# A change to a kernel

A Trainium2 kernel in raw Bass. Each change is traced through the code before it is run; then its result is given, and at the end why.

## The inputs

From the reference program:

~~~python
D_MODEL = 1024
BATCH = 1
SEQ = 512
DEPTH = 1
MLA_HEADS = 8
MLA_NOPE = 64
MLA_ROPE = 32
MLA_QK = MLA_NOPE + MLA_ROPE
MLA_V = 64
Q_LORA = 256
KV_LORA = 128
ROPE_THETA = 10000.0
Q_BLOCK = 128
RWKV_HEADS = 8
RWKV_HEAD = 64
RWKV_WIDTH = RWKV_HEADS * RWKV_HEAD
DECAY_LORA = 64
AAA_LORA = 64
GATE_LORA = 128
RWKV_SLAB = 3 * RWKV_WIDTH + DECAY_LORA + AAA_LORA + GATE_LORA
GN_EPS = 64e-5
IN_SIZES = (Q_LORA, KV_LORA, MLA_ROPE, RWKV_SLAB, D_MODEL, D_MODEL)
D_IN = sum(IN_SIZES)
N_EXPERTS = 32
TOP_K = 4
D_FF = D_MODEL
SWIGLU_LIMIT = 7.0
SWIGLU_ALPHA = 1.702
EXPERT_BLOCK = 128
NORM_EPS = 1e-6
kernel_name = 'hybrid_mla_rwkv7_moe_adaln'
~~~

The reference program's inputs, by name, type and shape:

~~~text
x: float32 [1, 512, 1024]
c: float32 [1, 1024]
positions: int32 [1, 512]
ada_w: float32 [1, 1024, 6144]
ada_b: float32 [1, 6144]
norm_mix_w: float32 [1, 1024]
norm_ffn_w: float32 [1, 1024]
w_in: float32 [1, 1024, 4256]
q_a_norm_w: float32 [1, 256]
w_q_up: float32 [1, 256, 768]
kv_a_norm_w: float32 [1, 128]
w_kv_up: float32 [1, 128, 1024]
q_norm_w: float32 [1, 96]
k_norm_w: float32 [1, 96]
w_o_mla: float32 [1, 512, 1024]
rwkv_mu: float32 [1, 1792]
rwkv_w0: float32 [1, 512]
rwkv_w2: float32 [1, 64, 512]
rwkv_a0: float32 [1, 512]
rwkv_a2: float32 [1, 64, 512]
rwkv_g2: float32 [1, 128, 512]
rwkv_k_k: float32 [1, 512]
rwkv_k_a: float32 [1, 512]
rwkv_r_k: float32 [1, 8, 64]
rwkv_ln_w: float32 [1, 512]
rwkv_ln_b: float32 [1, 512]
rwkv_w_o: float32 [1, 512, 1024]
w_out: float32 [1, 1024, 1024]
w_router: float32 [1, 1024, 32]
b_router: float32 [1, 32]
w_gate_up: float32 [1, 32, 1024, 2048]
b_gate_up: float32 [1, 32, 2048]
w_down: float32 [1, 32, 1024, 1024]
b_down: float32 [1, 32, 1024]
~~~

## The kernel

This version passes the check below. Parts that the changes do not touch are left out, as marked.

~~~python
import math
from contextlib import ExitStack
import concourse.bass as bass
from concourse import mybir
F32 = mybir.dt.float32
F32R = mybir.dt.float32r
I32 = mybir.dt.int32
U32 = mybir.dt.uint32
ALU = mybir.AluOpType
ACT = mybir.ActivationFunctionType
AX_X = mybir.AxisListType.X
P = 128
SEQ, D = 512, 1024
NT, KD = SEQ // P, D // P
HEADS, NOPE, ROPE, DV = 8, 64, 32, 64
QK = NOPE + ROPE
HALF = ROPE // 2
Q_LORA, KV_LORA = 256, 128
WIDTH = 512
# ... lines 20 to 26 left out
N_EXP, TOP_K, D_FF = 32, 4, 1024
# ... lines 28 to 32 left out
JOBS = 64
EMPTY = 2 * SEQ * TOP_K
# ... lines 35 to 45 left out
        self.sem, self.value, self.count = sem, {n: i + 1 for i, n in enumerate(names)}, 0
# ... lines 47 to 51 left out
    def at(self, name):
        return self.sem, self.value[name]
def names(fmt, n):
    return [fmt.format(i) for i in range(n)]
class Space:
    def __init__(self, nc, ctx, a):
        self.nc, self.ctx, self.a = nc, ctx, a
    def sb(self, ctx, **shapes):
        return [ctx.enter_context(self.nc.sbuf_tensor(f"sb_{name}", shape, dt)) for name, (shape, dt) in shapes.items()]
    def sem(self, ctx, name):
        return ctx.enter_context(self.nc.semaphore(name))
    def steps(self, ctx, name, order):
        return Steps(self.sem(ctx, name), order)
# ... lines 65 to 88 left out
PE_K = 4
# ... lines 90 to 93 left out
        (g.stage, g.sig, g.rep, g.ada_b_rows, g.ada_sum, g.mod1, g.xn, g.ss, g.rstd, g.mod1_cols, g.gain, g.ada_last) = g.sb(
            ctx, stage=([N_ROWS, P], F32), sig=([P, KD], F32), rep=([P, PE_K, P], F32),
            ada_b_rows=([P, 4, 512], F32), ada_sum=([P, 2, 512], F32), mod1=([P, 4, 512], F32),
            xn=([P, NT, D], F32), ss=([P, NT], F32), rstd=([P, NT], F32),
            mod1_cols=([P, 2 * KD], F32), gain=([P, KD], F32), ada_last=([P, KD, 512], F32))
# ... lines 99 to 101 left out
        accs, js, ks = range(PE_K, KD), range(4), range(KD)
        vec = g.steps(ctx, "a_vec", ["rows", "cols", "cond"] + names("r{}", PE_K) + [x for j in js for x in [f"a{j}_{k}" for k in accs] + (["rstd"] if j == 2 else [])]
                      + ["mcol", "gain"] + names("h{}", KD)[0::2])
        act = g.steps(ctx, "a_act", ["sig", "sq0", "sq1", "sq2", "sq3", "std", "mod0", "mod1"] + names("xn{}", NT) + ["mod2", "mod3"] + names("h{}", KD)[1::2])
        pe = g.steps(ctx, "a_pe", ["rows"] + [x for j in range(3) for x in (f"k{j}", f"p{j}")] + names("h{}", 6) + ["k3", "p3", "mcol", "h6", "h7"])
        ps = g.ps
        block = ctx.enter_context(nc.Block())
        bank_of = (4, 5, 6, 7, 2, 3, 4, 5)
        unused = g.hT[:, 0:2, :].rearrange("p a n -> p (a n)")
# ... lines 111 to 180 left out
            ve.tensor_copy(g.cols[:, :], ps[0][:, 0:N_ROWS]).then_inc(*vec("cols"))
# ... lines 182 to 262 left out
    for base in (0, -64):
        select(g.eye64[:, :], [[-1, 64]], ALU.not_equal, 1.0, base, 1)
    def copy_chunks(dst, src):
        for at in (slice(0, 64), slice(64, P)):
# ... lines 267 to 329 left out
        vec = g.steps(ctx, "b_vec", ["not_mu", "no_bias"] + late_at["front"] + [x for n in lerps[:10] for x in [n] + late_at.get(n, [])] + names("kk0{}", 4)
                      + [x for i in f4 for x in forms(i) + ({1: ["v0", "v1"], 2: ["v2", "v3"]}.get(i, []))]
                      + names("bv{}", 4))
        block = ctx.enter_context(nc.Block())
        bank = {n: g.ps[j % 8] for j, n in enumerate(outs)}
# ... lines 335 to 364 left out
            def product(name, pairs, cols=SEQ):
                j = outs.index(name)
                if j >= 8:
                    te.wait_ge(*(vec if outs[j - 8] in lerps else act).at(outs[j - 8]))
                for n, (lhsT, rhs) in enumerate(pairs):
                    mm = te.matmul(bank[name][:, 0:cols], lhsT, rhs, start=(n == 0), stop=(n == len(pairs) - 1))
                mm.then_inc(*pe(name))
# ... lines 372 to 529 left out
        (g.tok, g.square) = g.sb(ctx, tok=([P, 2, NT, 4, P], F32), square=([P, 2, SEQ], F32))
# ... lines 531 to 578 left out
        vec = g.steps(ctx, "c_vec", vec_names)
        block = ctx.enter_context(nc.Block())
        ps = g.ps
# ... lines 582 to 824 left out
def phase_mla(nc, g):
    with ExitStack() as ctx:
# ... lines 827 to 836 left out
        prob = g.qk[:, 0, :, :].rearrange("p h n -> p (h n)").rearrange("p (a n) -> p a n", n=SEQ)
# ... lines 838 to 842 left out
        ts, units = range(NT), range(NT * HEADS)
# ... lines 844 to 850 left out
        vec = g.steps(ctx, "d_vec", ["ones", "posf", "ang", "n0", "n1", "n2", "n3"] + [f"r{j}{i}" for j in range(2) for i in range(3)] + ["shift", "cl0", "cl1"]
                      + ["ksq", "kss", "m1", "m2", "vs0", "vs1", "bq", "bk0", "bk1"] + names("tab{}", 4) + names("kc{}", 4) + ["kd0", "kd1", "sv", "kr"]
                      + [x for t in ts for x in [f"{n}{t}" for n in ("red", "c1_", "s2_", "c2_", "s1_", "o1_", "o2_", "rk", "k0_", "k1_", "kr_")]
                         + ([f"tq{t - 1}0", f"tq{t - 1}1", f"fr{t - 1}", f"fs{t - 1}"] if t else []) + [f"rq{t}"]] + ["tq30", "tq31", "fr3", "fs3"]
                      + [x for u in units for x in ([f"ov{u - 3}"] if u >= 3 else []) + [f"mx{u}", f"ng{u}"] + ([f"rs{u - 1}"] if u else []) + ([f"md{late_after[u - 1]}"] if u - 1 in late_after else [])] + [f"rs{len(units) - 1}", f"ov{len(units) - 3}", f"ov{len(units) - 2}", f"ov{len(units) - 1}"])
# ... lines 856 to 867 left out
        ps = g.ps
# ... lines 869 to 968 left out
            po.tensor_tensor(mod_row[:, 2, :], mod_row[:, 2, :], ffn_row, ALU.mult).then_inc(*pool("g1"))
            po.wait_ge(*pool.at("g1"))
            po.tensor_tensor(mod_row[:, 2, :], mod_row[:, 2, :], ffn_row, ALU.add).then_inc(*pool("g2"))
# ... lines 972 to 1045 left out
        def _(ve):
# ... lines 1047 to 1050 left out
            by_token = lambda x, n: x.unsqueeze(2).broadcast_to([P, NT, n])
# ... lines 1052 to 1168 left out
def phase_output(nc, g):
    with ExitStack() as ctx:
        piece = ([P, 2, KD, 256], F32R)
        whole = ([P, KD, SEQ], F32R)
        (g.g_hi, g.g_lo, g.l_hi, g.l_lo, g.gated) = g.sb(ctx, g_hi=piece, g_lo=piece, l_hi=whole, l_lo=whole, gated=([P, 2, 512], F32))
        merged, sig_b = (buf[:, :, :].rearrange("p a (b n) -> p (a b) n", n=SEQ) for buf in (g.x, g.mod))
        ks, ts = range(KD), range(NT)
        rows_in, cols_in, gain_done = (g.sem(ctx, n) for n in ("rows_back", "mod_cols_in", "gain_done"))
        tiles = [f"{x}{i}" for x in ("oa", "ob", "ga", "gb") for i in ks] + [f"w{t}{n}" for n in range(4) for t in ts]
        pieces = [(GA + i // 2, i % 2) for i in range(4)] + [(GB + i // 2, i % 2) for i in range(4)] + [(WOUT + i // 2, i % 2) for i in range(4)]
        through = [f"g{x}{2 * i + 1}" for x in "ab" for i in range(4)] + [f"w3{n}" for n in range(4)]
# ... lines 1180 to 1191 stand in the diff
        @block.sync
        def _(sp):
# ... lines 1194 to 1200 left out
            sp.dma_start(g.x[:, :, :], g.a["x"][0].rearrange("(t p) d -> p t d", p=P)).then_inc(rows_in, 16)
# ... lines 1202 to 1214 stand in the diff
                te.wait_ge(*chunk_loaded(g, o))
                for i in ks:
                    product(f"o{x}{i}", [(slot(g, o)[:, k, P * i:P * i + P], src[:, k, :]) for k in range(FT)])
            for x in "ab":
                for i in ks:
                    n = 4 * (x == "b") + i // 2
                    te.wait_ge(*vec.at(f"p{n}"))
                    at = slice(P * (i % 2), P * (i % 2) + P)
# ... lines 1223 to 1235 stand in the diff
        @block.gpsimd
        def _(po):
            po.wait_ge(cols_in, 32)
            po.tensor_tensor(g.w_gain[:, :, :], g.w_router[:, :, :], g.mod_cols[:, 1, :].unsqueeze(2).broadcast_to([P, KD, N_EXP]), ALU.mult).then_inc(gain_done, 1)
        @block.scalar
        def _(sc):
            def split_hi(n):
                sc.wait_ge(*chunk_loaded(g, pieces[n][0]))
                if n >= 2:
                    sc.wait_ge(*pe.at(through[n - 2]))
                sc.copy(g.g_hi[:, n % 2, :, :], piece_of(n)).then_inc(*act(f"p{n}"))
            def sigmoid(x, i):
                sc.wait_ge(*pe.at(f"{x}{i}"))
                if i >= 2:
                    sc.wait_ge(*vec.at(f"{x}{i - 2}"))
                elif x == "gb":
                    sc.wait_ge(*vec.at(f"ga{i + 6}"))
                sc.activation(g.gated[:, i % 2, :], bank[f"{x}{i}"][:, :], ACT.Sigmoid).then_inc(*act(f"{x}{i}"))
# ... lines 1254 to 1256 left out
            def merged_hi(i):
                sc.wait_ge(*vec.at(f"m{i}"))
                if i == 0:
                    sc.wait_ge(*pe.at("gb7"))
                sc.copy(g.l_hi[:, i, :], merged[:, i, :]).then_inc(*act(f"m{i}"))
            for i in range(2):
                sc.copy(g.l_hi[:, 4 * i:4 * i + 4, :], g.hT[:, 4 * i:4 * i + 4, :]).then_inc(*act(f"hT{i}"))
# ... lines 1264 to 1268 left out
            split_hi(1)
            for i in range(4):
# ... lines 1271 to 1282 stand in the diff
        def _(ve):
            def split_lo(n):
                ve.wait_ge(*act.at(f"p{n}"))
                ve.tensor_tensor(g.g_lo[:, n % 2, :, :], piece_of(n), g.g_hi[:, n % 2, :, :].bitcast(F32), ALU.subtract).then_inc(*vec(f"p{n}"))
            for i in range(2):
                at = slice(4 * i, 4 * i + 4)
                ve.wait_ge(*act.at(f"hT{i}"))
                ve.tensor_tensor(g.l_lo[:, at, :], g.hT[:, at, :], g.l_hi[:, at, :].bitcast(F32), ALU.subtract).then_inc(*vec(f"hT{i}"))
# ... lines 1291 to 1293 left out
            def gate(x, dst, i):
# ... lines 1295 to 1297 left out
            def merged_lo(i):
                ve.wait_ge(*act.at(f"m{i}"))
                ve.tensor_tensor(g.l_lo[:, i, :], merged[:, i, :], g.l_hi[:, i, :].bitcast(F32), ALU.subtract).then_inc(*vec(f"s{i}"))
# ... lines 1301 to 1306 left out
            for i in range(4):
                gate("ga", merged, 2 * i)
# ... lines 1309 to 1321 stand in the diff
                    name, at = f"w{t}{n}", slice(256 * n, 256 * n + 256)
# ... lines 1323 to 1325 left out
                    ve.tensor_tensor(g.gated[:, 0, 0:256], bank[name][:, 0:256], g.mod[:, 0, at], ALU.mult).then_inc(*vec(name))
# ... lines 1327 to 1330 left out
class Turns:
    def __init__(self, sem, order):
        self.sem, self.place, self.n, self.done = sem, {s: i + 1 for i, s in enumerate(order)}, len(order), 0
        assert len(self.place) == self.n
    def __call__(self, name):
        self.done += 1
        assert self.place[name] == self.done, (name, self.place[name], self.done)
        return self.sem, 1
    def credit(self):
        return self.sem, self.n
    def at(self, name, turn):
        return self.sem, self.n * turn + (self.n + self.place[name])
    def before(self, name, turn):
        return self.sem, self.n * turn + self.place[name]
# ... lines 1345 to 1351 stand in the diff
    if what < 2 * GU:
# ... lines 1353 to 1357 left out
CHUNK_AT = list(range(2, 10)) + [0, 1, 10, 11]
# ... lines 1359 to 1367 stand in the diff
        h2 = area[:, 0:NT * D].rearrange("p (t d) -> p t d", t=NT)
        xT = area[:, NT * D:2 * NT * D].rearrange("p (k n) -> p k n", k=KD)
        (g.bias_raw, g.route_rows, g.top_i, g.slot_i, g.job_i, g.in_slot, g.in_job) = g.sb(ctx, bias_raw=([P, 2 * D_FF], F32), route_rows=([P, NT * D], F32), top_i=([P, NT, 8], U32), slot_i=([P, NT * TOP_K], I32), job_i=([P, NT * TOP_K], I32),
             in_slot=([P, NT * TOP_K, P], F32R), in_job=([P, NT * TOP_K, JOBS], F32R))
# ... lines 1372 to 1375 left out
        chosen = rows[:, 1024:1536].rearrange("p (t k e) -> p t k e", t=NT, k=TOP_K)
        placed = rows[:, 1536:2048].rearrange("p (t k e) -> p t k e", t=NT, k=TOP_K)
        mask = rows[:, 2048:2304].rearrange("p (t a e) -> p t a e", t=NT, a=2)
        weight = rows[:, 2304:2432].rearrange("p (t e) -> p t e", t=NT)
        logits = rows[:, 2432:2560].rearrange("p (t e) -> p t e", t=NT)
        rank = rows[:, 2560:2688].rearrange("p (t e) -> p t e", t=NT)
        base = rows[:, 2688:2720]
        ss, rstd = rows[:, 2720:2724], rows[:, 2724:2728]
        top = rows[:, 2728:2760].rearrange("p (t k) -> p t k", t=NT)
        idx = rows[:, 2760:2776].rearrange("p (t k) -> p t k", t=NT)
        neg, total, inv = rows[:, 2776:2780], rows[:, 2780:2784], rows[:, 2784:2788]
        ex = rows[:, 2788:2804].rearrange("p (t k) -> p t k", t=NT)
        place, slot_f, job_f = (rows[:, 2804 + 16 * i:2820 + 16 * i] for i in range(3))
        c_row, logitsT = rows[0:1, 2868:2900], rows[0:N_EXP, 3072:3584]
# ... lines 1390 to 1416 stand in the diff
            first = sp.value_load(g.table[0:1, 1:2], min_val=0, max_val=N_EXP - 1)
            for i, p in enumerate(FIRST):
                load_weights(g, sp, p, i, first)
            for p in range(4):
# ... lines 1421 to 1440 stand in the diff
            for t in ts:
                if t:
                    sc.wait_ge(*act.at(f"sq{t - 1}"))
                sc.activation(square, g.x[:, t, :], ACT.Square, accum_out=ss[:, t:t + 1]).then_inc(*act(f"sq{t}"))
            sc.wait_ge(*act.at("sq3"))
            sc.activation(rstd, ss, ACT.Sqrt, bias=g.eps[:, 0:1], scale=1.0 / D).then_inc(*act("std"))
            for k in ks[4:]:
# ... lines 1448 to 1458 stand in the diff
                for t in ts:
                    mm = te.transpose(ps[k][:, P * t:P * t + P], g.x[:, t, P * k:P * k + P], g.ident[:, :])
# ... lines 1461 to 1483 left out
            def rank(t):
# ... lines 1485 to 1500 left out
            te.matmul(ps[6][0:1, 0:64], g.iota_part[0:N_EXP, 0:1], g.job_of[0:N_EXP, :], start=True, stop=True).then_inc(*pe("table"))
            te.matmul(ps[5][0:1, 64:128], g.ones[0:N_EXP, 0:1], block_sum[0:N_EXP, 0:64], start=True, stop=True).then_inc(*pe("total"))
# ... lines 1503 to 1505 left out
            mm.then_inc(*pe("tok"))
            te.wait_ge(*vec.at("weight"))
# ... lines 1508 to 1518 stand in the diff
            ve.wait_ge(*pe.at("c"))
# ... lines 1520 to 1527 stand in the diff
            then(ve.tensor_tensor(logits, ps[3][:, 0:N_EXP * NT].rearrange("p (t e) -> p t e", t=NT),
                                  rstd.unsqueeze(2).broadcast_to([P, NT, N_EXP]), ALU.mult), "lg0")
            then(ve.tensor_tensor(logits, ps[2][:, 0:N_EXP].unsqueeze(1).broadcast_to([P, NT, N_EXP]), logits, ALU.add), "lg")
# ... lines 1531 to 1548 left out
            then(ve.tensor_tensor(g.prob[:, :, :], ex, inv.unsqueeze(2).broadcast_to([P, NT, TOP_K]), ALU.mult), "prob")
# ... lines 1550 to 1555 left out
            then(ve.tensor_copy(job_end, ps[5][0:64, 0:64]), "js")
            jobs = g.iota_row[0:64, 0:JOBS]
# ... lines 1558 to 1560 left out
            ve.tensor_tensor(g.job_of[0:64, :], oh_lt, job_end, ALU.mult).then_inc(*vec("table"))
            ve.wait_ge(*pe.at("base"))
            then(ve.tensor_scalar(base, ps[7][:, 0:N_EXP], float(P), None, ALU.mult), "base")
            ve.wait_ge(*pe.at("rank"))
            then(ve.tensor_tensor(rank, ps[1][:, 0:N_EXP * NT].rearrange("p (t e) -> p t e", t=NT), base.unsqueeze(1).broadcast_to([P, NT, N_EXP]), ALU.add), "rank")
            then(ve.tensor_tensor(placed, choice, rank.unsqueeze(2).broadcast_to([P, NT, TOP_K, N_EXP]), ALU.mult), "placed")
            then(ve.tensor_reduce(place.rearrange("p (t k) -> p t k", t=NT), placed, AX_X, ALU.add), "place")
            then(ve.tensor_copy(g.place_i[:, :], place), "place_i")
# ... lines 1569 to 1572 left out
            units = NT * TOP_K
            ve.tensor_tensor(g.in_slot[:, :, :], g.iota_row[:, :].unsqueeze(1).broadcast_to([P, units, P]), slot_f.unsqueeze(2).broadcast_to([P, units, P]),
                             ALU.is_equal).then_inc(*vec("in_slot"))
            then(ve.tensor_tensor(in_job, g.iota_row[:, 0:JOBS].unsqueeze(1).broadcast_to([P, units, JOBS]), job_f.unsqueeze(2).broadcast_to([P, units, JOBS]),
                                  ALU.is_equal), "in_job")
            goal = g.goal[:, :, :].rearrange("p t k -> p (t k)")
            ve.tensor_tensor(g.in_job[:, :, :], in_job, goal.unsqueeze(2).broadcast_to([P, units, JOBS]), ALU.mult).then_inc(*vec("in_tok"))
            ve.wait_ge(*pe.at("table"))
# ... lines 1581 to 1601 stand in the diff
        pair = ([P, KD, P], F32R)
        (g.e_hi, g.e_lo, g.x_hi, g.x_lo, g.a_hi, g.a_lo, g.row, g.tick, g.bias_pick) = g.sb(ctx, e_hi=([P, PARTS, 4, 512], F32R), e_lo=([P, PARTS, 4, 512], F32R), x_hi=pair, x_lo=pair, a_hi=pair, a_lo=pair,
             row=([P, 1], I32), tick=([P, 2], F32), bias_pick=([P, P], F32R))
        ts = range(NT)
        act_out = g.mod[:, 0, :]
        gated_c, up_c = (g.mod[:, 1, 512 * i:512 * i + 512].rearrange("p (a n) -> p a n", a=2) for i in range(2))
        ps = g.ps
# ... lines 1609 to 1628 stand in the diff
            return eng.value_load(g.table[0:1, 0:1], min_val=MIN_JOBS, max_val=MAX_JOBS)
# ... lines 1630 to 1633 left out
        def is_split(p, turn):
# ... lines 1635 to 1645 stand in the diff
            with sp.Fori(0, jobs) as turn:
                e = sp.value_load(g.table[0:1, bass.ds(turn + 1, 1)], min_val=0, max_val=N_EXP - 1)
# ... lines 1648 to 1650 left out
                    load_weights(g, sp, p, CHUNK_AT[p], after if p in (8, 9) else e)
# ... lines 1652 to 1662 stand in the diff
            sp.wait_ge(out_done, 16 * NT)
        @block.tensor
        def _(te):
# ... lines 1666 to 1669 left out
            def product(p, what, out, hi, lo):
                if what < 2 * GU:
                    k0, first, last = 4 * (what % 2), what % 2 == 0, what % 2 == 1
                else:
                    k0, first, last = 4 * ((what - 8) // 2), what < 10, what >= 10
                if first and what < 2 * GU:
                    te.matmul(out, g.bias_pick[:, :], g.bias[:, 256 * what:256 * what + 512], start=True, stop=False)
                for k in range(4):
                    w_hi, w_lo = g.e_hi[:, p % PARTS, k, :], g.e_lo[:, p % PARTS, k, :]
                    te.matmul(out, hi[:, k0 + k, :], w_hi, start=(first and k == 0 and what >= 2 * GU), stop=False)
                    te.matmul(out, hi[:, k0 + k, :], w_lo, start=False, stop=False)
                    mm = te.matmul(out, lo[:, k0 + k, :], w_hi, start=False, stop=(last and k == 3))
                return mm
# ... lines 1683 to 1692 left out
            jobs = job_count(te)
# ... lines 1694 to 1702 left out
            with te.Fori(0, jobs) as turn:
# ... lines 1704 to 1732 left out
                te.wait_ge(*vec.at("xl1", turn))
                gate_up(9, turn)
                te.wait_ge(*vec.at("tl3", turn))
                down(10, turn)
                down(11, turn)
            te.wait_ge(*vec.before("ac0", jobs))
            te.wait_ge(*act.before("y0", jobs))
# ... lines 1740 to 1752 stand in the diff
            def hi_part(p):
# ... lines 1754 to 1756 left out
            def gated(n):
# ... lines 1758 to 1764 stand in the diff
                hi_part(p).then_inc(*first_act(f"g{i}"))
                sc.wait_ge(*first_pe.at(f"xt{i}"))
                features_hi(i, 6 + i).then_inc(*first_act(f"xh{i}"))
            for p in range(3):
                sc.wait_ge(raw_in[p], 16)
# ... lines 1770 to 1776 stand in the diff
                def hi(p):
# ... lines 1778 to 1785 left out
                def gate(n, p):
# ... lines 1787 to 1815 left out
                hi(0)
# ... lines 1817 to 1823 stand in the diff
            store(1).then_inc(*last_act("y1"))
        @block.gpsimd
        def _(po):
            def tick(i):
                po.tensor_tensor(g.tick[:, i:i + 1], g.ones[:, 0:1], g.ones[:, 0:1], ALU.mult).then_inc(ticked, 1)
            jobs = job_count(po)
            po.wait_ge(*first_pe.at("xt1"))
            gather_rows(g, po, g.row_of[:, 1:2])
            with po.Fori(0, jobs) as turn:
                po.wait_ge(*act.at("y1", turn))
# ... lines 1834 to 1846 stand in the diff
                return ve.tensor_scalar(g.bias_pick[:, :], g.ones[:, :], g.job_of[:, job], None, ALU.mult)
# ... lines 1848 to 1850 left out
            def split(p):
                return ve.tensor_tensor(g.e_lo[:, p % PARTS, :, :], raw(p), g.e_hi[:, p % PARTS, :, :].bitcast(F32), ALU.subtract).then_inc(split_done[p % PARTS], 1)
            def ups(n):
                both = ps[n][:, :].rearrange("p (n a) -> p n a", a=2)
# ... lines 1855 to 1857 left out
            def activated(n):
# ... lines 1859 to 1864 stand in the diff
                ve.wait_ge(*first_act.at(f"g{i}"))
                split(p)
                ve.wait_ge(*first_act.at(f"xh{i}"))
                features_lo(i, 6 + i).then_inc(*first_vec(f"xl{i}"))
# ... lines 1869 to 1875 left out
            with ve.Fori(0, jobs) as turn:
# ... lines 1877 to 1879 left out
                def activation(n):
                    ve.wait_ge(*act.at(f"gc{n}", turn))
                    clipped(n).then_inc(*vec(f"uc{n}"))
                    ve.wait_ge(*vec.at(f"uc{n}", turn))
                    activated(n).then_inc(*vec(f"ac{n}"))
# ... lines 1885 to 1910 left out
                turned_lo(3, 7)
# ... lines 1912 to 1937 stand in the diff
    with ExitStack() as ctx:
# ... lines 1939 to 1946 left out
        g.ps = [ctx.enter_context(nc.psum_tensor(f"bank{i}", [P, 512], F32)) for i in range(8)]
# ... lines 1948 to 1953 left out
        with ExitStack() as mixer:
            (g.ring, g.cond, g.hT, g.eye64, g.gram_mask, g.causal, g.chunk_mask, g.level_mask, g.by_head, g.from_head, g.qk_w, g.freq, g.pos,
             g.w_lo, g.w_g) = g.sb(
# ... lines 1957 to 1959 left out
                w_lo=([P, WIDTH], F32), w_g=([P, WIDTH], F32))
# ... lines 1961 to 1968 left out
            (g.oT,) = g.sb(mixer, oT=([P, FT, SEQ], F32))
# ... lines 1970 to 1985 stand in the diff
_INS = ["x", "c", "positions", "ada_w", "ada_b", "norm_mix_w", "norm_ffn_w", "w_in",
# ... lines 1987 to 2004 left out
~~~

## The check

Each version is built for the chip and then run in the instruction-level simulator with its race detector on. The run must end, and the outputs must be finite and agree with the reference within bounds. A version can fail by a data race, a semaphore race, a deadlock, NaN or inf, wrong values, a read of memory that it has not written, or a refusal by the build. The simulator fills memory that was never written with NaN and refuses most reads of bytes that still belong to an earlier tile.

## Change 1, to the kernel above

~~~diff
--- before.py
+++ after.py
@@ -1180,12 +1180,12 @@
         pe = g.steps(ctx, "e_pe", tiles)
         act = g.steps(ctx, "e_act", names("hT{}", 2) + names("oa{}", 4) + ["p0"] + names("oa{}", 8)[4:] + ["p1"]
                       + [x for i in range(4) for x in (f"ga{2 * i}", f"ga{2 * i + 1}", f"p{i + 2}")]
-                      + [x for i in range(4) for x in (f"gb{2 * i}", f"gb{2 * i + 1}", f"p{i + 6}")]
-                      + names("m{}", 8) + ["p10", "p11"])
-        both = [x for i in ks for x in ((f"gb{i}", f"m{i}") + ((f"p{6 + i // 2}",) if i % 2 else ()))]
+                      + [x for i in range(3) for x in (f"gb{2 * i}", f"gb{2 * i + 1}", f"p{i + 6}")]
+                      + ["gb6", "m0", "gb7"] + names("m{}", 8)[1:] + ["p9", "p10", "p11"])
+        both = [x for i in ks[:-1] for x in ((f"gb{i}", f"m{i}") + ((f"p{6 + i // 2}",) if i % 2 else ()))] + ["s0", "gb7", "m7"]
         evens = [x for n in range(4) for t in ts for x in ([f"w{t}{n}", f"x_w{t}{n}"] + ([f"p{n + 9}"] if t == 0 and n in (1, 2) else []))]
         vec = g.steps(ctx, "e_vec", names("hT{}", 2) + names("ob{}", 4) + ["p0"] + names("ob{}", 8)[4:] + ["p1"]
-                      + [x for i in range(4) for x in (f"ga{2 * i}", f"ga{2 * i + 1}", f"p{i + 2}")] + both + names("s{}", 8) + evens)
+                      + [x for i in range(4) for x in (f"ga{2 * i}", f"ga{2 * i + 1}", f"p{i + 2}")] + both + names("s{}", 8)[1:] + ["p9"] + evens)
         block = ctx.enter_context(nc.Block())
         bank = {n: g.ps[j % 8] for j, n in enumerate(tiles)}
         reader = {n: (act if n[0] == "g" or n[:2] == "oa" else vec) for n in tiles}
@@ -1202,13 +1202,14 @@
             sp.dma_start(g.mod[:, :, :], g.mod_rows.partition_broadcast(P).rearrange("p a r n -> p (a r) n")).then_inc(rows_in, 16)
         @block.tensor
         def _(te):
-            def product(name, pairs, cols=SEQ, first=False):
+            def freed(name):
+                j = tiles.index(name)
+                te.wait_ge(*reader[tiles[j - 8]].at(tiles[j - 8]))
+            def product(name, pairs, cols=SEQ):
                 j = tiles.index(name)
                 if j >= 8:
                     te.wait_ge(*reader[tiles[j - 8]].at(tiles[j - 8]))
                 for n, (lhsT, rhs) in enumerate(pairs):
-                    if first and n % 3 == 0:
-                        te.wait_ge(*vec.at(f"s{n // 3}"))
                     mm = te.matmul(bank[name][:, 0:cols], lhsT, rhs, start=(n == 0), stop=(n == len(pairs) - 1))
                 mm.then_inc(*pe(name))
             for x, o, src in (("a", OA, g.oT), ("b", OB, g.yT)):
@@ -1223,13 +1224,29 @@
                     w_hi, w_lo = g.g_hi[:, n % 2, :, at], g.g_lo[:, n % 2, :, at]
                     product(f"g{x}{i}", [y for k in ks for y in ((w_hi[:, k, :], g.l_hi[:, k, :]), (w_hi[:, k, :], g.l_lo[:, k, :]),
                                                                  (w_lo[:, k, :], g.l_hi[:, k, :]))])
-            for n in range(4):
+            te.wait_ge(*vec.at("p8"))
+            for t in ts:
+                freed(f"w{t}0")
+            for k in ks:
+                w_hi, w_lo = g.g_hi[:, 0, k, :], g.g_lo[:, 0, k, :]
+                te.wait_ge(*act.at(f"m{k}"))
+                for t in ts:
+                    at = slice(P * t, P * t + P)
+                    te.matmul(bank[f"w{t}0"][:, 0:256], g.l_hi[:, k, at], w_hi, start=(k == 0), stop=False)
+                    te.matmul(bank[f"w{t}0"][:, 0:256], g.l_hi[:, k, at], w_lo, start=False, stop=False)
+                te.wait_ge(*vec.at(f"s{k}"))
+                for t in ts:
+                    at = slice(P * t, P * t + P)
+                    mm = te.matmul(bank[f"w{t}0"][:, 0:256], g.l_lo[:, k, at], w_hi, start=False, stop=(k == KD - 1))
+                    if k == KD - 1:
+                        mm.then_inc(*pe(f"w{t}0"))
+            for n in range(1, 4):
                 te.wait_ge(*vec.at(f"p{8 + n}"))
                 w_hi, w_lo = g.g_hi[:, n % 2, :, :], g.g_lo[:, n % 2, :, :]
                 for t in ts:
                     at = slice(P * t, P * t + P)
                     product(f"w{t}{n}", [y for k in ks for y in ((g.l_hi[:, k, at], w_hi[:, k, :]), (g.l_hi[:, k, at], w_lo[:, k, :]),
-                                                                 (g.l_lo[:, k, at], w_hi[:, k, :]))], 256, n == 0 and t == 0)
+                                                                 (g.l_lo[:, k, at], w_hi[:, k, :]))], 256)
         def piece_of(n):
             chunk, half = pieces[n]
             return slot(g, chunk)[:, :, 256 * half:256 * half + 256]
@@ -1271,12 +1288,16 @@
                 sigmoid("ga", 2 * i)
                 sigmoid("ga", 2 * i + 1)
                 split_hi(i + 2)
-            for i in range(4):
+            for i in range(3):
                 sigmoid("gb", 2 * i)
                 sigmoid("gb", 2 * i + 1)
                 split_hi(i + 6)
-            for i in ks:
+            sigmoid("gb", 6)
+            merged_hi(0)
+            sigmoid("gb", 7)
+            for i in ks[1:]:
                 merged_hi(i)
+            split_hi(9)
             split_hi(10)
             split_hi(11)
         @block.vector
@@ -1309,13 +1330,16 @@
                 gate("ga", merged, 2 * i + 1)
                 split_lo(i + 2)
             for i in ks:
+                if i == KD - 1:
+                    merged_lo(0)
                 gate("gb", sig_b, i)
                 ve.wait_ge(*vec.at(f"gb{i}"))
                 ve.tensor_tensor(merged[:, i, :], merged[:, i, :], sig_b[:, i, :], ALU.add).then_inc(*vec(f"m{i}"))
-                if i % 2:
+                if i % 2 and i < KD - 1:
                     split_lo(6 + i // 2)
-            for i in ks:
+            for i in ks[1:]:
                 merged_lo(i)
+            split_lo(9)
             ve.wait_ge(rows_in, 32)
             for n in range(4):
                 for t in ts:
@@ -1345,7 +1369,6 @@
 N_POS, RAW, PARTS = 12, 6, 4
 GU = 4
 FIRST = (10, 11)
-PE_BACK = 3
 def raw_slot(g, p):
     return g.w_raw[:, p % RAW, :].rearrange("p (k n) -> p k n", k=4)
 def load_weights(g, sp, p, what, e):
@@ -1359,9 +1382,9 @@
 def gather_rows(g, po, at):
     po.indirect_dma_start(out=g.x_slot[:, :], out_offset=None, in_=g.h2_rows[:, :], in_offset=bass.IndirectOffsetOnAxis(ap=at, axis=0),
                           bounds_check=SEQ - 1, oob_is_err=False).then_inc(g.x_in, 16)
-def scatter_rows(g, po, sem):
-    po.indirect_dma_start(out=g.y_rows[:, :], out_offset=bass.IndirectOffsetOnAxis(ap=g.goal_now[:, 0:1], axis=0), in_=g.y[:, :], in_offset=None,
-                          bounds_check=SEQ * TOP_K + P - 1, oob_is_err=False).then_inc(sem, 16)
+def add_rows(g, po, sem):
+    po.indirect_dma_start(out=g.y_rows[:, :], out_offset=bass.IndirectOffsetOnAxis(ap=g.row_now[:, 0:1], axis=0), in_=g.y[:, :], in_offset=None,
+                          bounds_check=SEQ + P - 1, oob_is_err=False, compute_op=ALU.add).then_inc(sem, 16)
 def phase_route(nc, g):
     with ExitStack() as ctx:
         area = g.w_raw[:, :, :].rearrange("p a n -> p (a n)")
@@ -1390,27 +1413,29 @@
         in_job = rows[:, 3072:4096].rearrange("p (u j) -> p u j", j=JOBS)
         square = g.mod[:, 0, :]
         ts, ks = range(NT), range(KD)
-        pe = g.steps(ctx, "f_pe", names("h{}", KD) + ["c", "cb", "lgT", "lg", "count", "js", "base", "rank", "table", "total", "tok", "wT"])
-        act = g.steps(ctx, "f_act", names("sq{}", NT) + ["std"] + names("h{}", KD)[4:] + names("xr{}", NT)[1:] + names("ex{}", NT))
-        vec = g.steps(ctx, "f_vec", names("h{}", KD)[:4] + ["c", "rstd", "g0", "s0", "lgT", "lg0", "lg"]
+        pe = g.steps(ctx, "f_pe", names("h{}", KD) + ["c", "cb", "lgT", "lg", "count", "js", "base", "rank", "table", "total", "tok", "wT", "prob_of"])
+        act = g.steps(ctx, "f_act", names("sq{}", NT) + ["std"] + names("h{}", KD)[4:] + ["xr2", "xr3"] + names("ex{}", NT) + ["bias_hi"])
+        vec = g.steps(ctx, "f_vec", ["g0"] + names("h{}", KD)[:4] + ["c", "rstd", "s0", "s1", "lgT", "lg0", "lg"]
                       + names("max{}", NT) + names("mi{}", NT) + ["idx", "neg", "choice", "mask", "mask2",
                          "later2a", "later2b", "inv", "prob", "counts", "b0", "b1", "b2", "b3", "js", "jg", "je", "lt", "table",
                          "base", "rank", "placed", "place", "place_i", "slot_i", "job_i", "slot_f", "job_f", "in_slot", "in_job", "in_tok",
-                         "tab", "nb", "goal", "tok", "bias_up", "bias_hi", "bias_lo", "chosen", "weight", "wT"] + [f"d{t}{k}" for t in ts for k in range(PE_BACK)])
-        pool = g.steps(ctx, "f_pool", ["bias", "job_of", "x_slot", "spare"] + [f"{x}{t}" for t in range(1, NT) for x in "gs"])
+                         "tab", "nb", "bias_up", "chosen", "weight", "goal", "tok", "in_prob", "bias_lo", "wT", "prob_of"])
+        pool = g.steps(ctx, "f_pool", ["g1", "g2", "g3", "bias", "s2", "s3", "job_of", "x_slot", "spare"])
         bias_in = g.sem(ctx, "bias_in")
         block = ctx.enter_context(nc.Block())
         ps = g.ps
         @block.sync
         def _(sp):
-            sp.wait_ge(*pool.at("bias"))
             for i in range(2):
                 at = slice(N_EXP * i, N_EXP * i + N_EXP)
                 sp.dma_start(g.bias_raw[at, :], g.a["b_gate_up"][0]).then_inc(bias_in, 16)
             sp.dma_start(g.b_down[:, :], g.a["b_down"][0]).then_inc(bias_in, 16)
             for t in ts:
-                sp.wait_ge(*(pool if t else vec).at(f"s{t}"))
+                sp.wait_ge(*(pool if t >= 2 else vec).at(f"s{t}"))
                 sp.dma_start(g.h2_rows[P * t:P * t + P, :], h2[:, t, :]).then_inc(g.h2_out, 16)
+            sp.wait_ge(*pool.at("x_slot"))
+            for t in range(NT + 1):
+                sp.dma_start(g.y_rows[P * t:P * t + P, :], g.x_slot[:, :]).then_inc(g.zeroed, 16)
             sp.wait_ge(*vec.at("tab"))
             sp.wait_ge(*pe.at("lgT"))
             sp.wait_ge(g.h2_out, 16 * NT)
@@ -1421,20 +1446,24 @@
                 load_weights(g, sp, p, CHUNK_AT[p], first)
         @block.gpsimd
         def _(po):
+            for t in ts[1:]:
+                po.tensor_tensor(h2[:, t, :], g.x[:, t, :], g.mod[:, 2, :], ALU.mult).then_inc(*pool(f"g{t}"))
+            po.wait_ge(*pool.at("g3"))
             po.memset(g.bias_raw[64:P, :], 0.0).then_inc(*pool("bias"))
+            po.wait_ge(*pool.at("bias"))
+            for t in ts[2:]:
+                po.wait_ge(*act.at(f"xr{t}"))
+                po.tensor_tensor(h2[:, t, :], h2[:, t, :], g.mod[:, 1, :], ALU.add).then_inc(*pool(f"s{t}"))
+            po.wait_ge(*pool.at("s3"))
             po.memset(g.job_of[64:P, :], 0.0).then_inc(*pool("job_of"))
             po.wait_ge(*pool.at("job_of"))
             po.memset(g.x_slot[:, :], 0.0).then_inc(*pool("x_slot"))
             po.wait_ge(*pool.at("x_slot"))
-            po.iota(g.goal_now[:, :], [[1, 1]], base=SEQ * TOP_K, channel_multiplier=1).then_inc(*pool("spare"))
+            po.iota(g.row_now[:, :], [[1, 1]], base=SEQ, channel_multiplier=1).then_inc(*pool("spare"))
             po.wait_ge(*pool.at("spare"))
-            for t in ts[1:]:
-                po.wait_ge(*act.at(f"xr{t}"))
-                po.tensor_tensor(h2[:, t, :], h2[:, t, :], g.mod[:, 2, :], ALU.mult).then_inc(*pool(f"g{t}"))
-                po.wait_ge(*pool.at(f"g{t}"))
-                po.tensor_tensor(h2[:, t, :], h2[:, t, :], g.mod[:, 1, :], ALU.add).then_inc(*pool(f"s{t}"))
             po.wait_ge(g.h2_out, 16 * NT)
             po.wait_ge(*vec.at("tok"))
+            po.wait_ge(g.zeroed, 16 * (NT + 1))
             gather_rows(g, po, g.row_of[:, 0:1])
         @block.scalar
         def _(sc):
@@ -1448,11 +1477,14 @@
                 sc.wait_ge(*pe.at(f"h{k}"))
                 sc.copy(xT[:, k, :], ps[k][:, :]).then_inc(*act(f"h{k}"))
             sc.wait_ge(*vec.at("rstd"))
-            for t in ts[1:]:
-                sc.activation(h2[:, t, :], g.x[:, t, :], ACT.Copy, scale=rstd[:, t:t + 1]).then_inc(*act(f"xr{t}"))
+            for t in ts[2:]:
+                sc.wait_ge(*pool.at(f"g{t}"))
+                sc.activation(h2[:, t, :], h2[:, t, :], ACT.Copy, scale=rstd[:, t:t + 1]).then_inc(*act(f"xr{t}"))
             sc.wait_ge(*vec.at("neg"))
             for t in ts:
                 sc.activation(ex[:, t, :], top[:, t, 0:TOP_K], ACT.Exp, bias=neg[:, t:t + 1], accum_out=total[:, t:t + 1]).then_inc(*act(f"ex{t}"))
+            sc.wait_ge(*vec.at("bias_up"))
+            sc.copy(g.bias[:, :], g.bias_raw[:, :]).then_inc(*act("bias_hi"))
         @block.tensor
         def _(te):
             def features(k):
@@ -1508,11 +1540,16 @@
             for t in ts:
                 mm = te.transpose(ps[3][0:N_EXP, P * t:P * t + P], weight[:, t, :], g.ident[:, :])
             mm.then_inc(*pe("wT"))
+            te.wait_ge(*vec.at("in_prob"))
+            for u in range(NT * TOP_K):
+                mm = te.matmul(ps[0][:, JOBS:2 * JOBS], g.in_slot[:, u, :].bitcast(F32), in_job[:, u, :], start=(u == 0), stop=(u == NT * TOP_K - 1))
+            mm.then_inc(*pe("prob_of"))
         @block.vector
         def _(ve):
             def then(ins, name):
                 ins.then_inc(*vec(name))
                 ve.wait_ge(*vec.at(name))
+            ve.tensor_tensor(h2[:, 0, :], g.x[:, 0, :], g.mod[:, 2, :], ALU.mult).then_inc(*vec("g0"))
             for k in ks[:4]:
                 ve.wait_ge(*pe.at(f"h{k}"))
                 ve.tensor_copy(xT[:, k, :], ps[k][:, :]).then_inc(*vec(f"h{k}"))
@@ -1520,8 +1557,10 @@
             ve.tensor_tensor(c_row, ps[1][0:1, 0:N_EXP], g.b_router[0:1, :], ALU.add).then_inc(*vec("c"))
             ve.wait_ge(*act.at("std"))
             then(ve.reciprocal(rstd, rstd), "rstd")
-            then(ve.scalar_tensor_tensor(h2[:, 0, :], g.x[:, 0, :], rstd[:, 0:1], g.mod[:, 2, :], ALU.mult, ALU.mult), "g0")
-            ve.tensor_tensor(h2[:, 0, :], h2[:, 0, :], g.mod[:, 1, :], ALU.add).then_inc(*vec("s0"))
+            for t in range(2):
+                if t:
+                    ve.wait_ge(*pool.at("g1"))
+                ve.scalar_tensor_tensor(h2[:, t, :], h2[:, t, :], rstd[:, t:t + 1], g.mod[:, 1, :], ALU.mult, ALU.add).then_inc(*vec(f"s{t}"))
             ve.wait_ge(*pe.at("lgT"))
             ve.tensor_copy(logitsT, ps[0][0:N_EXP, :]).then_inc(*vec("lgT"))
             ve.wait_ge(*pe.at("lg"))
@@ -1581,21 +1620,23 @@
             ve.tensor_copy(g.table[0:1, 1:1 + JOBS], ps[6][0:1, 0:JOBS]).then_inc(*vec("tab"))
             ve.wait_ge(*pe.at("total"))
             ve.tensor_copy(g.table[0:1, 0:1], ps[5][0:1, 64:65]).then_inc(*vec("nb"))
-            ve.wait_ge(*pe.at("tok"))
-            then(ve.tensor_scalar(g.goal_of[:, :], ps[0][:, 0:JOBS], float(EMPTY), None, ALU.add), "goal")
-            ve.tensor_scalar(g.row_of[:, :], g.goal_of[:, :], 2, None, ALU.logical_shift_right).then_inc(*vec("tok"))
             ve.wait_ge(bias_in, 16 * 3)
+            ve.wait_ge(*pool.at("bias"))
             up = g.bias_raw[:, :].rearrange("p (n a) -> p n a", a=2)[:, :, 1]
-            then(ve.tensor_scalar(up, up, 1.0, None, ALU.add), "bias_up")
-            then(ve.tensor_copy(g.bias[:, :], g.bias_raw[:, :]), "bias_hi")
-            ve.tensor_tensor(g.bias[N_EXP:2 * N_EXP, :], g.bias_raw[N_EXP:2 * N_EXP, :], g.bias[N_EXP:2 * N_EXP, :].bitcast(F32), ALU.subtract).then_inc(*vec("bias_lo"))
+            ve.tensor_scalar(up, up, 1.0, None, ALU.add).then_inc(*vec("bias_up"))
             then(ve.tensor_tensor(chosen, choice, wide(g.prob[:, :, :]), ALU.mult), "chosen")
             ve.tensor_reduce(weight, chosen.rearrange("p t k e -> p t e k"), AX_X, ALU.add).then_inc(*vec("weight"))
+            ve.wait_ge(*pe.at("tok"))
+            then(ve.tensor_scalar(g.row_of[:, :], ps[0][:, 0:JOBS], float(EMPTY), None, ALU.add), "goal")
+            ve.tensor_scalar(g.row_of[:, :], g.row_of[:, :], 2, None, ALU.logical_shift_right).then_inc(*vec("tok"))
+            share = g.prob[:, :, :].rearrange("p t k -> p (t k)")
+            ve.tensor_tensor(in_job, in_job, share.unsqueeze(2).broadcast_to([P, units, JOBS]), ALU.mult).then_inc(*vec("in_prob"))
+            ve.wait_ge(*act.at("bias_hi"))
+            ve.tensor_tensor(g.bias[N_EXP:2 * N_EXP, :], g.bias_raw[N_EXP:2 * N_EXP, :], g.bias[N_EXP:2 * N_EXP, :].bitcast(F32), ALU.subtract).then_inc(*vec("bias_lo"))
             ve.wait_ge(*pe.at("wT"))
             ve.tensor_copy(g.wT[:, :], ps[3][0:N_EXP, :]).then_inc(*vec("wT"))
-            for t in ts:
-                for k in range(PE_BACK):
-                    ve.tensor_scalar(g.diag[:, t, k, :], g.ident[:, :], g.prob[:, t, k:k + 1], None, ALU.mult).then_inc(*vec(f"d{t}{k}"))
+            ve.wait_ge(*pe.at("prob_of"))
+            ve.tensor_copy(g.prob_of[:, :], ps[0][:, JOBS:2 * JOBS]).then_inc(*vec("prob_of"))
 GATED_MAX = ALPHA * LIMIT / (1.0 + math.exp(-ALPHA * LIMIT))
 def phase_experts(nc, g):
     with ExitStack() as ctx:
@@ -1609,20 +1650,20 @@
         pe = Turns(g.sem(ctx, "m_pe"), ["w0", "tr0", "w1", "w2", "w3", "tr1", "w4", "xt0", "w5", "tr2", "w6", "xt1", "w7", "tr3", "w8", "w9", "w10", "w11"])
         act = Turns(g.sem(ctx, "m_act"), ["y1", "h3", "th0", "h4", "gc1", "h5", "h6", "th1", "gc2", "h7", "xh0", "h8", "th2", "gc3", "h9", "xh1", "h10",
                                           "th3", "h11", "h0", "gc0", "h1", "y0", "h2"])
-        vec = Turns(g.sem(ctx, "m_vec"), ["tl0", "uc1", "ac1", "tl1", "uc2", "ac2", "xl0", "bp", "tl2", "uc3", "ac3", "xl1", "tl3", "goal",
+        vec = Turns(g.sem(ctx, "m_vec"), ["tl0", "uc1", "ac1", "tl1", "uc2", "ac2", "xl0", "bp", "tl2", "uc3", "ac3", "xl1", "tl3", "share", "goal",
                                           "uc0", "ac0"])
         split_done = [g.sem(ctx, f"split_done{i}") for i in range(PARTS)]
         raw_in = g.raw_in
-        row_ready, all_stored, last_goal = g.sem(ctx, "row_ready"), g.sem(ctx, "all_stored"), g.sem(ctx, "last_goal")
+        row_ready, last_stored, last_goal = g.sem(ctx, "row_ready"), g.sem(ctx, "last_stored"), g.sem(ctx, "last_goal")
         ticked = g.sem(ctx, "ticked")
         x_in, y_out = g.x_in, g.sem(ctx, "y_out")
         first_pe = g.steps(ctx, "first_pe", ["y", "xt0", "xt1", "g0"])
         first_act = g.steps(ctx, "first_act", ["g0", "xh0", "g1", "xh1", "h0", "h1", "h2"])
-        first_vec = g.steps(ctx, "first_vec", ["y", "bp", "xl0", "xl1", "uc0"])
+        first_vec = g.steps(ctx, "first_vec", ["y", "share", "bp", "xl0", "xl1", "uc0"])
         last_act = g.steps(ctx, "last_act", ["y1"])
         last_pe = g.steps(ctx, "last_pe", names("t{}", NT))
-        last_vec = g.steps(ctx, "last_vec", [f"{x}{t}" for t in ts for x in ("sum", "gate", "out")])
-        back_in = [[g.sem(ctx, f"back_in{t}{h}") for h in range(2)] for t in ts]
+        last_vec = g.steps(ctx, "last_vec", [f"{x}{t}" for t in ts for x in ("gb", "xb")] + [f"{x}{t}" for t in ts for x in ("gate", "out")])
+        back_in = [g.sem(ctx, f"back_in{t}") for t in ts]
         out_done = g.sem(ctx, "out_done")
         block = ctx.enter_context(nc.Block())
         def job_count(eng):
@@ -1635,11 +1676,8 @@
             return split_done[p % PARTS], 3 * turn + (p // PARTS + 1 + (1 if p % PARTS >= 2 else 0))
         def is_split_before(p, turn):
             return split_done[p % PARTS], 3 * turn + 1
-        def back(t, k):
-            part = (g.e_hi, g.e_lo)[t // 2][:, 2 * (t % 2) + k // 2, :, :].rearrange("p k n -> p (k n)")
-            return part[:, D * (k % 2):D * (k % 2) + D].bitcast(F32)
-        def back_pair(t, h):
-            return (g.e_hi, g.e_lo)[t // 2][:, 2 * (t % 2) + h, :, :].rearrange("p k n -> p (k n)").bitcast(F32)
+        def back(t):
+            return g.e_hi[:, t, 0:2, :].rearrange("p k n -> p (k n)").bitcast(F32)
         @block.sync
         def _(sp):
             jobs = job_count(sp)
@@ -1652,11 +1690,9 @@
                 for p in range(4):
                     sp.wait_ge(*is_split(p - RAW + N_POS, turn))
                     load_weights(g, sp, p, CHUNK_AT[p], after)
-            sp.wait_ge(all_stored, 1)
-            by_token = g.y_rows[0:SEQ * TOP_K, :].rearrange("(t p k) n -> t p (k n)", p=P, k=TOP_K)
+            sp.wait_ge(last_stored, 16)
             for t in ts:
-                for h in range(2):
-                    sp.dma_start(back_pair(t, h), by_token[t][:, 2 * D * h:2 * D * h + 2 * D]).then_inc(back_in[t][h], 16)
+                sp.dma_start(back(t), g.y_rows[P * t:P * t + P, :]).then_inc(back_in[t], 16)
             for t in ts:
                 sp.wait_ge(*last_vec.at(f"out{t}"))
                 sp.dma_start(g.out[0, P * t:P * t + P, :], g.x[:, t, :]).then_inc(out_done, 16)
@@ -1740,13 +1776,7 @@
             te.wait_ge(*last_act.at("y1"))
             for t in ts:
                 for n in range(2):
-                    te.matmul(ps[2 * t + n][:, :], g.wT[:, P * t:P * t + P], g.b_down[:, 512 * n:512 * n + 512], start=True, stop=False)
-            for t in ts:
-                for k in range(PE_BACK):
-                    if k % 2 == 0:
-                        te.wait_ge(back_in[t][k // 2], 16)
-                    for n in range(2):
-                        mm = te.matmul(ps[2 * t + n][:, :], g.diag[:, t, k, :], back(t, k)[:, 512 * n:512 * n + 512], start=False, stop=(k == PE_BACK - 1))
+                    mm = te.matmul(ps[2 * t + n][:, :], g.wT[:, P * t:P * t + P], g.b_down[:, 512 * n:512 * n + 512], start=True, stop=True)
                 mm.then_inc(*last_pe(f"t{t}"))
         @block.scalar
         def _(sc):
@@ -1758,7 +1788,7 @@
                 gate = ps[n][:, :].rearrange("p (n a) -> p n a", a=2)[:, :, 0]
                 return sc.activation(gated_c[:, n % 2, :], gate, ACT.Silu, scale=ALPHA)
             def store(n):
-                return sc.copy(g.y[:, 512 * n:512 * n + 512], ps[4 + n][:, :])
+                return sc.activation(g.y[:, 512 * n:512 * n + 512], ps[4 + n][:, :], ACT.Copy, scale=g.prob_now[:, 0:1])
             jobs = job_count(sc)
             for i, p in enumerate(FIRST):
                 sc.wait_ge(raw_in[p % RAW], 16)
@@ -1770,7 +1800,7 @@
                 if p == 2:
                     sc.wait_ge(*first_pe.at("g0"))
                 hi_part(p).then_inc(*first_act(f"h{p}"))
-            sc.wait_ge(*first_vec.at("y"))
+            sc.wait_ge(*first_vec.at("share"))
             sc.wait_ge(*pe.credit())
             gated(0).then_inc(*act.credit())
             with sc.Fori(0, jobs) as turn:
@@ -1817,7 +1847,7 @@
                 gate(0, 9)
                 hi(1)
                 sc.wait_ge(*pe.at("w10", turn))
-                sc.wait_ge(y_out, 16 * turn + 16)
+                sc.wait_ge(*vec.at("goal", turn))
                 store(0).then_inc(*act("y0"))
                 hi(2)
             sc.wait_ge(*pe.before("w11", jobs))
@@ -1834,13 +1864,13 @@
                 po.wait_ge(*vec.before("goal", turn))
                 po.wait_ge(ticked, 2 * turn + 1)
                 tick(0)
-                scatter_rows(g, po, y_out)
+                add_rows(g, po, y_out)
                 po.wait_ge(row_ready, turn + 1)
                 tick(1)
                 gather_rows(g, po, g.row[:, 0:1])
             po.wait_ge(*last_act.at("y1"))
             po.wait_ge(last_goal, 1)
-            scatter_rows(g, po, y_out)
+            add_rows(g, po, last_stored)
         @block.vector
         def _(ve):
             def bias_pick(job):
@@ -1859,6 +1889,7 @@
                 return ve.scalar_tensor_tensor(act_out[:, 256 * n:256 * n + 256], gated_c[:, n % 2, :], GATED_MAX, up_c[:, n % 2, :], ALU.min, ALU.mult)
             jobs = job_count(ve)
             ve.memset(g.y[:, 0:512], 0.0).then_inc(*first_vec("y"))
+            ve.memset(g.prob_now[:, :], 0.0).then_inc(*first_vec("share"))
             ve.memset(g.unused[:, 2:3], 0.0).then_inc(ticked, 1)
             bias_pick(slice(0, 1)).then_inc(*first_vec("bp"))
             for i, p in enumerate(FIRST):
@@ -1912,26 +1943,28 @@
                 ve.wait_ge(*pe.at("xt1", turn))
                 ve.tensor_scalar(g.row[:, :], g.row_of[:, bass.ds(turn + 2, 1)], 0, None, ALU.add).then_inc(row_ready, 1)
                 ve.wait_ge(y_out, 16 * turn + 16)
-                ve.tensor_scalar(g.goal_now[:, :], g.goal_of[:, bass.ds(turn, 1)], 0, None, ALU.add).then_inc(*vec("goal"))
+                ve.tensor_scalar(g.prob_now[:, :], g.prob_of[:, bass.ds(turn, 1)], 0, None, ALU.add).then_inc(*vec("share"))
+                ve.tensor_scalar(g.row_now[:, :], g.row_of[:, bass.ds(turn, 1)], 0, None, ALU.add).then_inc(*vec("goal"))
                 lo(10)
                 lo(11)
                 activation(0)
                 lo(0)
                 lo(1)
             ve.memset(g.unused[:, 1:2], 0.0).then_inc(last_goal, 1)
-            ve.wait_ge(y_out, 16 * jobs + 16)
-            ve.memset(g.unused[:, 0:1], 0.0).then_inc(all_stored, 1)
             for t in ts:
                 ve.wait_ge(*last_pe.at(f"t{t}"))
-                for k in range(PE_BACK, TOP_K):
-                    if k == PE_BACK:
-                        ve.wait_ge(back_in[t][k // 2], 16)
-                    for n in range(2):
-                        at = slice(512 * n, 512 * n + 512)
-                        mm = ve.scalar_tensor_tensor(g.mod[:, t % 3, at], back(t, k)[:, at], g.prob[:, t, k:k + 1], ps[2 * t + n][:, :], ALU.mult, ALU.add)
-                mm.then_inc(*last_vec(f"sum{t}"))
-                ve.wait_ge(*last_vec.at(f"sum{t}"))
-                ve.tensor_tensor(g.mod[:, t % 3, :], g.mod[:, t % 3, :], g.mod[:, 3, :], ALU.mult).then_inc(*last_vec(f"gate{t}"))
+                if t >= 3:
+                    ve.wait_ge(*last_vec.at(f"xb{t - 3}"))
+                for n in range(2):
+                    at = slice(512 * n, 512 * n + 512)
+                    mm = ve.tensor_tensor(g.mod[:, t % 3, at], ps[2 * t + n][:, :], g.mod[:, 3, at], ALU.mult)
+                mm.then_inc(*last_vec(f"gb{t}"))
+                ve.wait_ge(*last_vec.at(f"gb{t}"))
+                ve.tensor_tensor(g.x[:, t, :], g.x[:, t, :], g.mod[:, t % 3, :], ALU.add).then_inc(*last_vec(f"xb{t}"))
+            for t in ts:
+                ve.wait_ge(back_in[t], 16)
+                ve.wait_ge(*last_vec.at(f"out{t - 3}" if t >= 3 else "xb3"))
+                ve.tensor_tensor(g.mod[:, t % 3, :], back(t), g.mod[:, 3, :], ALU.mult).then_inc(*last_vec(f"gate{t}"))
                 ve.wait_ge(*last_vec.at(f"gate{t}"))
                 ve.tensor_tensor(g.x[:, t, :], g.x[:, t, :], g.mod[:, t % 3, :], ALU.add).then_inc(*last_vec(f"out{t}"))
 def decoder_layer(nc, a, out):
@@ -1970,16 +2003,17 @@
             phase_mla(nc, g)
             phase_output(nc, g)
         with ExitStack() as moe:
-            (g.w_raw, g.bias, g.b_down, g.job_of, g.table, g.goal_of, g.row_of, g.place_i, g.prob, g.wT, g.unused, g.x_slot, g.y, g.goal_now,
-             g.diag) = g.sb(
+            (g.w_raw, g.bias, g.b_down, g.job_of, g.table, g.prob_of, g.row_of, g.place_i, g.prob, g.wT, g.unused, g.x_slot, g.y, g.row_now,
+             g.prob_now) = g.sb(
                 moe, w_raw=([P, RAW, 2048], F32), bias=([P, 2 * D_FF], F32R), b_down=([N_EXP, D], F32), job_of=([P, JOBS], F32),
-                table=([1, JOBS + 1], I32), goal_of=([P, JOBS], I32), row_of=([P, JOBS], I32), place_i=([P, NT * TOP_K], I32), prob=([P, NT, TOP_K], F32),
-                wT=([N_EXP, SEQ], F32), unused=([P, 8], F32), x_slot=([P, D], F32), y=([P, D], F32), goal_now=([P, 1], I32),
-                diag=([P, NT, PE_BACK, P], F32))
+                table=([1, JOBS + 1], I32), prob_of=([P, JOBS], F32), row_of=([P, JOBS], I32), place_i=([P, NT * TOP_K], I32), prob=([P, NT, TOP_K], F32),
+                wT=([N_EXP, SEQ], F32), unused=([P, 8], F32), x_slot=([P, D], F32), y=([P, D], F32), row_now=([P, 1], I32),
+                prob_now=([P, 1], F32))
             g.raw_in = [g.sem(moe, f"raw_in{i}") for i in range(RAW)]
             g.h2_out = g.sem(moe, "h2_out")
             g.x_in = g.sem(moe, "x_in")
-            g.y_rows = nc.dram_tensor("y_rows", (SEQ * TOP_K + P, D), F32, kind="Internal").ap()
+            g.zeroed = g.sem(moe, "zeroed")
+            g.y_rows = nc.dram_tensor("y_rows", (SEQ + P, D), F32, kind="Internal").ap()
             g.h2_rows = nc.dram_tensor("h2_rows", (SEQ, D), F32, kind="Internal").ap()
             phase_route(nc, g)
             phase_experts(nc, g)
~~~

### Trace

1. The diff in order.
   - Output phase lists: p9 moves from the gb loop to after m7. m0 goes before gb7 on ScalarE, and s0 goes before gb7 on VectorE.
   - Output TensorE: w00..w30 run as four interleaved groups in banks 0..3, with k outermost.
   - `scatter_rows` becomes `add_rows`: an accumulating indirect DMA into `y_rows`, now 640 rows.
   - Route: h2 is split over VectorE, GpSimd and ScalarE. `y_rows` is zeroed from `x_slot`, `bias_hi` moves to ScalarE, and `prob_of` is added through bank 0 columns 64:128.
   - Experts: `prob_now` scales `store`, "share" precedes "goal", and y0 waits on goal.
   - Tail: one readback per token tile, with no diag matmuls.
   - Allocations: diag is gone; goal_of becomes prob_of at the same size.

2. Output, step orders.
   - ScalarE issues gb0 gb1 p6, gb2 gb3 p7, gb4 gb5 p8, gb6, m0, gb7, m1..m7, p9, p10, p11. That is the list.
   - VectorE at i=1,3,5 emits p6, p7, p8. At i=7 it emits s0, gb7, m7, then s1..s7, p9. That is `both` plus the rest.

3. Output, is there a cycle through m0?
   - `merged_hi(0)` waits vec m0 and pe gb7.
   - Product gb7 has j=31. It waits act ga7 and vec p7, both earlier.
   - p7 needs act p7, whose through[5] is gb3. `sigmoid("gb",7)` then needs vec gb5, given at i=5.
   - s0 waits act m0, and gate gb7 follows. Nothing points back.
   - l_hi[0] and l_lo[0] are overwritten only after pe gb7, directly for the first and through act m0 for the second.

4. Output, the interleaved groups.
   - w00..w30 are j=32..35, so banks 0..3. `freed` waits the act readers gb0..gb3.
   - At k=0 only the first matmul per bank has start=True. Each bank holds one group, so the Trainium skill's PSUM warning about a second `first_mm` clearing a neighbour's bits is not met.
   - k=0 waits act m0 and vec s0; k=4 waits m4 and s4; k=7 waits m7 and s7, and increments pe w00..w30 in tile order.
   - p8 sits in g buffer 0 after through[6]=gb5, and p10 overwrites it after through[8]=w30.
   - p9 overwrites buffer 1 after gb7, and n=1 waits vec p9. VectorE issues p9 before the evens that wait on pe.
   - The x reload waits are left out; s7 is still the last reader of merged.

5. Route, who writes h2?
   - t=0: VectorE g0, then the fused op after `then(..., "rstd")`, which passes g0's count.
   - t=1: GpSimd g1, then VectorE waits `pool.at("g1")`.
   - t=2,3: GpSimd g, ScalarE xr in place after waiting it, then GpSimd s after act xr.
   - `sync` picks vec for t<2 and pool for t>=2, matching.
   - Pool order g1 g2 g3 bias s2 s3 job_of x_slot spare equals the code. h2 occupies columns 0:4096 of w_raw, and the first weight loads go to slots 10%6=4 and 5, columns 8192 up.

6. Route, the removed wait on "bias".
   - The DMAs write `bias_raw` rows 0:32 and 32:64; the memset writes 64:128. They are disjoint.
   - VectorE waits bias_in 48 and pool bias before bias_up, ScalarE waits bias_up, and bias_lo waits act bias_hi. Every reader of all 128 rows is behind both writers.

7. Zeroing.
   - Five DMAs of `x_slot` cover rows 0..639, after pool x_slot.
   - GpSimd waits zeroed 80 before its first gather, so the gather cannot overwrite `x_slot` during those reads, and later adds on that queue follow.
   - `sync` waits x_slot, which needs s3 but nothing later from `sync`, so no cycle appears.

8. `prob_of`.
   - `in_prob` scales `in_job` in place on VectorE after in_tok read it; g.in_job is a separate tile.
   - Does start=True in bank 0 harm "tok"? The tok group is finished, and VectorE has read columns 0:64 in "goal", before in_prob, which TensorE waits on. No two engines meet in the bank.
   - Operands are both F32: in_slot bitcast (0/1 values) and in_job.
   - vec order tab nb bias_up chosen weight goal tok in_prob bias_lo wT prob_of equals the code. The pe order ends tok wT prob_of. weight is issued before VectorE waits pe tok, so no knot.

9. Accumulating rows.
   - An empty slot gives 4096, shifted 1024, above the bound 639 and dropped as before.
   - The Trainium skill's DMA page says indices must be unique within one DMA. A job carries one expert and a token's four choices differ, so rows are distinct. The spare index is 512+p, also distinct.
   - The same page says an accumulate beside another access of the bytes loses writes. Add at turn 0 waits `vec.before("goal", 0)`, met by the credit. VectorE's goal at turn waits y_out 16*turn+16, the add just issued. Add at turn+1 waits that goal. The last add waits last_goal, behind y_out 16*jobs.
   - Accumulation is issued from GpSimd, the engine that page requires.

10. `prob_now`.
    - The memset to 0 precedes the loop, and ScalarE waits "share". At turn 0 store(1) multiplies the old bank 5 by zero and the rows go to the spare area.
    - VectorE rewrites `prob_now` after y_out 16*turn+16. That add was issued after y1 of the turn, so y1's read is over.
    - store(0) waits goal, after share; the next turn's store(1) uses the same value. After the loop the final store(1) still sees job jobs-1.
    - The lost y_out wait on y0 is carried by goal. Could goal depend on y0? It needs xt1, tl3 and y_out, all ahead of y0; lo(10) and lo(11) need h10 and h11, also ahead.

11. Tail.
    - `back(t)` reuses e_hi. Final hi(2) precedes last y1 on ScalarE, lo(1) precedes the last_goal memset on VectorE, and w11 precedes y1. GpSimd waits both signals, and `sync` waits last_stored 16.
    - VectorE order is gb0 xb0 .. gb3 xb3, gate0 out0 .. gate3 out3. mod[:,0] at t=3 waits xb0; gates 0..2 wait xb3; gate3 waits out0.
    - Each gb op has one PSUM input. The sum is x + gate*(bias) + gate*(rows), the former total, and down-bias weights still come through wT.

12. Weighing. The riskiest new access is the read-modify-write of `y_rows`. It is closed by `ve.wait_ge(y_out, 16 * turn + 16)` before goal, and by the zeroed wait. No fault remains on the printed lines; residual doubt lies in left-out waits of the output phase. The forecast is that the version passes.

Verdict before the run: it passes the check (chance of passing: 85 in 100).

### Result

The version passed the check. It also gave the right result on a Trainium2 chip.

## Why change 1 passed

A near version failed with a data race:

~~~text
RaceCondition: Serialization hazard (Pool instruction with Q7 core 4 writing SBUF partitions 64-79 then Pool instruction with Q7 core 0 writing SBUF partitions 64-79): the earlier instruction is Pool instruction #116 and engine Pool is only synchronized with Pool instructions through #113 when the current instruction issues; two Q7 cores both reading, or both writing, the same 16 SBUF partitions at the same time can corrupt data and hang the Pool engine (seen on trn2 hardware). Make the Pool engine wait for the earlier instruction's completion before it issues the current one.
Earlier instruction:
[cut]
~~~

From that version to this one:

~~~diff
--- before.py
+++ after.py
@@ -1449,8 +1449,11 @@
             for t in ts[1:]:
                 po.tensor_tensor(h2[:, t, :], g.x[:, t, :], g.mod[:, 2, :], ALU.mult).then_inc(*pool(f"g{t}"))
+            po.wait_ge(*pool.at("g3"))
             po.memset(g.bias_raw[64:P, :], 0.0).then_inc(*pool("bias"))
+            po.wait_ge(*pool.at("bias"))
             for t in ts[2:]:
                 po.wait_ge(*act.at(f"xr{t}"))
                 po.tensor_tensor(h2[:, t, :], h2[:, t, :], g.mod[:, 1, :], ALU.add).then_inc(*pool(f"s{t}"))
+            po.wait_ge(*pool.at("s3"))
             po.memset(g.job_of[64:P, :], 0.0).then_inc(*pool("job_of"))
             po.wait_ge(*pool.at("job_of"))
~~~

The easiest place to break is GpSimd's reordered queue. `g1` to `g3` write `h2[:, t, :]` from partition 0, so core 4 writes partitions 64-79. The next instruction, `po.memset(g.bias_raw[64:P, :], 0.0)`, starts at 64, and cores count from the operand's start, so core 0 writes 64-79. The tiles differ, but the partitions are shared. The rule comes from the message: two Q7 cores must not write the same 16 partitions at once, so Pool must wait for completion. The GPSIMD page adds that consecutive Pool instructions are no barrier between cores.

`po.wait_ge(*pool.at("g3"))` closes this. The near version lacked it, and its message reports core 4 then core 0, both writing 64-79. Instruction #116 is likely `g3`, with 114 to 116 being `g1` to `g3`. The later pair `s3` then `po.memset(g.job_of[64:P, :], 0.0)` has the same core order and also fits the count, since waiting `xr3` orders `g3` but not `s3`; `po.wait_ge(*pool.at("s3"))` closes it. `po.wait_ge(*pool.at("bias"))` orders the reverse change, memset to `s2`; that pair alone is not run.

The trace in hindsight. The forecast was right. The outcome rested on steps 2 to 11 finding every order closed, but the near version's hazard was not examined. Step 5 recites "Pool order g1 g2 g3 bias s2 s3 job_of x_slot spare" and matches it only against the code's order; step 6 weighs "bias" only against the DMAs into `bias_raw` and its readers. Neither maps Q7 cores for operands starting at 64, so the three new Pool waits went unweighed. Step 4's remark on the x reload rested on left-out lines ("The x reload waits are left out"). The pass settles that doubt and the accumulate order of step 9 for the tested inputs.

To carry over. When a change reorders GpSimd compute instructions, list each operand's start partition. Where neighbours start differently and touch the same 16-partition groups, look for a completion wait between them, even if the tiles differ.
